# A WKV, memory-attention and MLP layer with seven-product Winograd matmuls

A Trainium2 kernel in Tile, and a series of changes to it. Each change is traced through the code, then its result is given.

The kernel runs one layer over 1024 positions in two blocks of 512: input projections, a chunked WKV recurrence, a merge, attention over 256 memory rows, and a squared-ReLU MLP. Python generators stand for streams; `Scheduler.run` interleaves them by a model of engine times and by keys in `done`, and so fixes the order in which instructions are issued, while the framework adds the semaphores from tile accesses. fp32 operands are split into `hi` and `lo` parts, and three matmuls per product accumulate in PSUM banks tagged `g`, `s`, `c` and `y`. The MLP replaces eight half-size products by seven; `w_sums` builds the weight sums 5, 7, 6 and 3 in DRAM scratch with plain copies from SP and accumulating DMAs from POOL. `w_loads` holds the loads of those sums by `w_key`, and `unit_out` and `sums` form the operands of the second matmul.

## The inputs

The reference program's inputs, by name, type and shape:

~~~text
x: float32 [1, 1024, 1024]
mem: float32 [1, 256, 1024]
norm_mix: float32 [1, 1024]
w_in: float32 [1, 1024, 5408]
b_gate: float32 [1, 2048]
mu_shift: float32 [1, 1824]
w0: float32 [1, 512]
w_lora_w: float32 [1, 64, 512]
a0: float32 [1, 512]
w_lora_a: float32 [1, 64, 512]
w_lora_g: float32 [1, 160, 512]
k_k: float32 [1, 512]
k_a: float32 [1, 512]
r_k: float32 [1, 8, 64]
ln_x_w: float32 [1, 512]
ln_x_b: float32 [1, 512]
conv_w: float32 [1, 3, 1, 512]
w_proj_a: float32 [1, 512, 1024]
w_proj_b: float32 [1, 512, 1024]
w_out_mix: float32 [1, 1024, 1024]
norm_xattn: float32 [1, 1024]
norm_mem: float32 [1, 1024]
w_q: float32 [1, 1024, 1024]
w_kv: float32 [1, 1024, 2048]
w_xo: float32 [1, 1024, 1024]
norm_mlp: float32 [1, 1024]
w_up: float32 [1, 1024, 4096]
w_down: float32 [1, 4096, 1024]
norm_final: float32 [1024]
~~~

## The kernel

This version passes the check below. Parts that the changes do not touch are left out, as marked.

~~~python
import math
from contextlib import ExitStack
import concourse.bass as bass
import concourse.tile as tile
from concourse import mybir
from concourse.masks import make_identity
from concourse._compat import with_exitstack
F32 = mybir.dt.float32
F32R = mybir.dt.float32r
AF = mybir.ActivationFunctionType
ALU = mybir.AluOpType
AX = mybir.AxisListType
PSUM = bass.MemoryType.PSUM
DRAM = bass.MemoryType.DRAM
P = 128
D = 1024
S = 1024
NB = 2
TB = 512
KD = D // P
C = 64
NCH = TB // C
HC = 512
NMEM = 256
DFF = 4096
RMS_EPS = 1e-6
LN_EPS = 64e-5
KAPPA = math.exp(-0.5)
OFF_R, OFF_K, OFF_V = 0, 512, 1024
OFF_WA, OFF_GD, OFF_CB, OFF_CC, OFF_CX, OFF_GA = 1536, 1664, 1824, 2336, 2848, 3360
VEC_ROWS = [
# ... lines 32 to 34 left out
class Scheduler:
    def __init__(self, nc):
        self.nc = nc
        self.free = {"PE": 0.0, "DVE": 0.0, "ACT": 0.0, "POOL": 0.0, "SP": 0.0, "DMA": 0.0, "LD": 0.0}
        self.writes, self.reads, self.base, self.end = {}, {}, {}, {}
        self.side = []
        self.cold = 10
        self.mode = (128, 128)
        self.port = {"DVE": [], "POOL": []}
    @staticmethod
    def size(ap):
        n = 1
        for d in ap.shape[1:]:
            n *= d
        return n
    @staticmethod
    def key(ap):
        return getattr(ap, "tensor", ap).name
    def cost(self, eng, meth, aps):
        n = self.size(aps[0])
        psum = any(self.key(a).startswith("ps") for a in aps)
        if eng == "ACT":
            return (0.05 if psum else 0.093) + (0.093 if len(aps) > 2 else 0.0) + n / 1200
        if eng == "DVE":
            if meth == "reciprocal":
# ... lines 60 to 99 left out
    def proxies(self):
        return (Proxy(self, "PE", self.nc.tensor), Proxy(self, "ACT", self.nc.scalar),
                Proxy(self, "DVE", self.nc.vector), Proxy(self, "POOL", self.nc.gpsimd),
                Proxy(self, "SP", self.nc.sync))
# ... lines 104 to 117 left out
    def over(a, b):
        return a[0] < b[1] and b[0] < a[1] and a[2] < b[3] and b[2] < a[3]
    def written(self, ap, eng=None):
        k, r = self.key(ap), self.region(ap)
        t = self.base.get(k, 0.0)
        for q, end, lat, e in self.writes.get(k, ()):
            if self.over(q, r) and not e == eng == "PE":
                t = max(t, end if e == eng != "POOL" else end + lat)
        return t
    def read(self, ap):
        k, r = self.key(ap), self.region(ap)
        return max([0.0] + [end for q, end in self.reads.get(k, ()) if self.over(q, r)])
# ... lines 130 to 159 left out
    def shared(self, eng, st, end):
        other = self.port["POOL" if eng == "DVE" else "DVE"]
        old = self.now() - 20.0
        other[:] = [x for x in other if x[1] > old]
        end += sum(max(0.0, min(e, end) - max(s, st)) for s, e in other)
        self.port[eng].append((st, end))
        return end
    def now(self):
        return self.free["PE"]
    def need(self, *tiles):
        return max(self.written(t) for t in tiles) + 0.7
    def pace(self, eng, slack=0.3):
        return self.free[eng] - slack
    def spawn(self, gen, first=False):
        c = [gen, 0.0]
        if first:
            self.side.insert(0, c)
        else:
            self.side.append(c)
        return c
    def is_ready(self, c):
        return c[1]() if callable(c[1]) else c[1] <= self.now()
    def step(self, c):
        try:
            w = next(c[0])
            c[1] = self.now() if w is None else w
            return True
        except StopIteration:
            return False
    def run(self, main):
        m = [main, 0.0]
        live = True
        while live or self.side:
# ... lines 193 to 197 left out
            else:
# ... lines 199 to 202 left out
                assert w, "no stream can go on"
                self.free["PE"] = max(self.free["PE"], min(w))
class Proxy:
    def __init__(self, sch, name, eng):
        self.sch, self.name, self.eng = sch, name, eng
    def __getattr__(self, meth):
        fn = getattr(self.eng, meth)
        def call(*args, **kw):
            aps = [a for a in list(args) + [v for k, v in kw.items() if k != "accum_out"] if hasattr(a, "shape")]
            outs = [aps[0]] + ([kw["accum_out"]] if kw.get("accum_out") is not None else [])
            self.sch.note(self.name, "pow" if kw.get("op") == ALU.pow else meth, outs, aps[1:])
            return fn(*args, **kw)
        return call
# ... lines 216 to 221 left out
):
    nc = tc.nc
    sch = Scheduler(nc)
    PE, ACT, DVE, POOL, SP = sch.proxies()
    ctx.enter_context(tc.manual_schedule())
    ap = ctx.enter_context(tc.tile_pool(name="ap", bufs=1))
    bp = ctx.enter_context(tc.tile_pool(name="bp", bufs=1))
    cp = ctx.enter_context(tc.tile_pool(name="cp", bufs=1))
    sp = ctx.enter_context(tc.tile_pool(name="sp", bufs=1))
    pp = ctx.enter_context(tc.tile_pool(name="pp", bufs=1, space=PSUM))
    dp = ctx.enter_context(tc.tile_pool(name="dp", bufs=1, space=DRAM))
    uid = [0]
    def nm(s):
        uid[0] += 1
        return f"{s}_{uid[0]}"
    LIVE_P, SPARE = 28, 4
    BUFS = {"H": 44, "wr": 2, "wh": 2, "wl": 2, "st": 4, "sh": 2, "ex": 2, "sm": 10, "s1": 4, "s2": 2,
            "g": 3, "s": 2, "c": 2, "y": 1}
    FIRST = ("gmix", "ones1", "mhalf", "bd1")
    BIG = ("H", "wr", "wh", "wl", "st")
    slots = {}
    def slot(tag, t):
        q = slots.setdefault(tag, [])
        if len(q) == BUFS[tag]:
            old = min(q, key=lambda u: sch.end.get(u, 0.0))
            q.remove(old)
            sch.base[sch.key(t)] = sch.end.get(old, 0.0)
        q.append(sch.key(t))
        return t
    def sb(tag, shape, dt=F32):
        t = "H" if tag in ("P", "wr+", "wh+", "wl+") else tag
        if t in BIG:
            return slot(t, bp.tile(shape, dt, tag=t, name=nm(tag), bufs=BUFS[t]))
        return slot(t, sp.tile(shape, dt, tag=t, name=nm(tag), bufs=BUFS[t]))
    def ps(tag, shape):
        return slot(tag, pp.tile(shape, F32, tag=tag, name=nm("ps" + tag), bufs=BUFS[tag]))
    held = {"n": 4}
    def hold(shape, dt=F32):
        held["n"] += 1
        return sb("P", shape, dt)
    def drop(n):
        held["n"] -= n
    def const(shape, name, dt=F32):
        return (ap if name in FIRST else cp).tile(shape, dt, tag=name, name=name)
    def scratch(shape, name):
        return dp.tile(shape, F32, tag=name, name=name)
    def mm(o, l, r, start=True, stop=True):
        PE.matmul(o, l, r, start=start, stop=stop)
    def blk(b):
        return slice(b * TB, (b + 1) * TB)
    need, pace = sch.need, sch.pace
    pend = {"st": 0}
    def dma(dst, src, key=None):
        names = [sch.key(dst)] + (["st"] if sch.key(src).startswith("st") else [])
        def gen():
            yield need(src, dst)
            SP.dma_start(dst, src)
            for n in names:
                pend[n] -= 1
            if key is not None:
                done.add(key)
        for n in names:
            pend[n] = pend.get(n, 0) + 1
        sch.spawn(gen(), first=True)
    def quiet():
        while sch.free["DMA"] > sch.now() + 1.0:
            yield sch.free["DMA"] - 1.0
    def settled(*ds):
        return lambda: all(pend.get(sch.key(d), 0) == 0 for d in ds)
    evs = {"n": 0}
    def room():
        return pend["st"] < 2 and evs["n"] < 2
# ... lines 294 to 300 left out
    def w_cols(w, c0, k0=0, n=P):
        return [(w[k0:k0 + D, c0:c0 + n].rearrange("(k p) n -> p k n", p=P), 0, KD)], [P, KD, n]
    def w_pair(wa, wb, c0):
        return [(w[:, c0:c0 + P].rearrange("(k p) n -> p k n", p=P), 4 * i, 4 * i + 4) for i, w in enumerate((wa, wb))], \
            [P, KD, P]
    def w_wide(w, k0, c0):
        return [(w[k0:k0 + 512, c0:c0 + 256].rearrange("(k p) n -> p k n", p=P), 0, 4)], [P, 4, 256]
    def w_half(w, t, half):
        n = w.shape[1] // 2
        rows = w.rearrange("(k t p) n -> t k p n", t=2, p=P) if w.shape[0] == D else \
            w.rearrange("(t k p) n -> t k p n", t=2, p=P)
        return rows[t][:, :, half * n:(half + 1) * n]
    ws = {"raw": 0, "split": 0, "made": 0, "closed": 0, "next": 0, "live": 0, "raws": {}, "tiles": {}}
    w_key = {}
    def w_raw(i):
        raw = ws["raws"][i] = sb("wr+" if i > first_mlp and i % 4 > 1 else "wr", wlist[i][1])
        ws["live"] += 1
        return raw
    def w_load(i, raw):
        for src, k0, k1 in wlist[i][0]:
            SP.dma_start(raw[:, k0:k1, :], src)
        ws["raw"] += 1
    def w_loads():
        for i in range(2, len(wlist)):
            if i < first_mlp:
                yield lambda: i < ws["split"] + 2
            else:
                yield lambda: ws["live"] + 1 <= BUFS["wr"] + 2
            if i in w_key:
                yield until(*w_key[i])
            raw = w_raw(i)
            yield need(raw) - 0.3
            w_load(i, raw)
    def w_sums():
        yield until(*[("xd", b, k) for b in range(NB) for k in range(KD)])
        def put(dst, src):
            yield from quiet()
            yield need(dst, src)
            SP.dma_start(dst, src)
        def add(dst, src):
            yield need(dst) + 1.0
            POOL.dma_start(dst, src, accum_op=ALU.add)
        for w, sums, key, n in ((w_up[0], d_su, "su", 1), (w_down[0], d_s, "s", 2)):
            a11, a21, a12, a22 = (w_half(w, t, half) for t in range(2) for half in range(2))
            for q in range(w.shape[0] // (2 * n * P)):
                ks = slice(q * n, (q + 1) * n)
                s5, s7, s6, s3 = (sums[p][ks] for p in (5, 7, 6, 3))
                yield from put(s5, a21[ks])
                yield from put(s7, a11[ks])
                yield from add(s5, a22[ks])
                yield from add(s7, a21[ks])
                yield from put(s6, s5)
                yield from add(s6, a11[ks])
                yield from put(s3, s6)
                yield from add(s3, a12[ks])
                yield need(s3)
                done.add((key, q))
    def w_made(hi, lo):
        ws["tiles"][ws["made"]] = (hi, lo)
        ws["made"] += 1
    def w_splits():
        for i in range(len(wlist)):
            yield lambda: i < ws["raw"]
            raw = ws["raws"].pop(i)
            yield lambda: ws["made"] < ws["closed"] + (2 if i < first_mlp else 3)
            yield need(raw) - 0.2
            if wlist[i][1][2] == 32:
                hi = sb("wh", [P, KD, 64], F32R)
                ACT.activation(hi[:, :, 0:32], raw[:], AF.Copy)
                yield need(hi[:, :, 0:32]) - 0.3
                DVE.tensor_tensor(hi[:, :, 32:64], raw[:], hi[:, :, 0:32].bitcast(F32), op=ALU.subtract)
                w_made(hi, None)
                ws["split"] += 1
                ws["live"] -= 1
                continue
            more = "+" if i > first_mlp and ws["made"] % 3 == 2 else ""
            hi = sb("wh" + more, wlist[i][1], F32R)
            lo = sb("wl" + more, wlist[i][1], F32R)
            n = wlist[i][1][1]
            parts = 4 if i < 2 or i - 1 in light or i in light else 1
            for q in range(parts):
                ks = slice(q * n // parts, (q + 1) * n // parts)
                ACT.activation(hi[:, ks], raw[:, ks], AF.Copy)
            for q in range(parts):
                ks = slice(q * n // parts, (q + 1) * n // parts)
                yield need(hi[:, ks]) - 0.3
                (POOL if i < 2 else DVE).tensor_tensor(lo[:, ks], raw[:, ks], hi[:, ks].bitcast(F32), op=ALU.subtract)
            w_made(hi, lo)
            ws["split"] += 1
            ws["live"] -= 1
    def w_take(out_):
        i = ws["next"]
        ws["next"] += 1
        yield lambda: i in ws["tiles"]
        out_.append(ws["tiles"].pop(i))
    def w_close():
        ws["closed"] += 1
    win = w_in[0]
    def job_off(kind, i):
        return {"r": OFF_R, "k": OFF_K, "v": OFF_V, "wa": OFF_WA, "gd": OFF_GD, "cb": OFF_CB,
                "cc": OFF_CC, "cx": OFF_CX, "ga": OFF_GA, "gb": OFF_GA + D}[kind] + i * P
    PROJ = [("wa", 0), ("k", 0), ("r", 0), ("v", 0), ("k", 1), ("r", 1), ("v", 1), ("k", 2), ("gd", 0), ("gd", 1),
# ... lines 403 to 405 left out
    PROJ += [("gb", i) for i in range(8)] + [("ga", i) for i in range(8)]
    wlist += [w_cols(win, job_off(k, i), n=32 if (k, i) == ("gd", 1) else P) for k, i in PROJ]
    MIX = [("k", i) for i in range(8)] + [("v", i) for i in range(4)] + [("m", i) for i in range(8)]
    for k, n in MIX:
        if k != "m":
            light.update(range(len(wlist), len(wlist) + (2 if k == "v" else 1)))
        if k == "k":
            wlist.append(w_cols(w_kv[0], n * P))
# ... lines 414 to 419 left out
    NP_ = DFF // (2 * P)
    DOWN = (1, 2, 6, 5, 7, 3, 4)
    first_mlp = len(wlist)
    d_su = {p: scratch([KD // 2, P, DFF // 2], f"d_su{p}") for p in (5, 7, 6, 3)}
    d_s = {p: scratch([NP_, P, D // 2], f"d_s{p}") for p in (5, 7, 6, 3)}
    for i in range(NP_):
        cs = slice(i * P, (i + 1) * P)
        for m, pair in enumerate((((0, 0), (1, 0)), (6, 5), (7, 3), ((1, 1),))):
            srcs = [d_su[q] if q in d_su else w_half(w_up[0], *q) for q in pair]
            if m in (1, 2):
                w_key[len(wlist)] = [("su", q) for q in range(4)]
            wlist.append(([(src[:, :, cs].rearrange("k p n -> p k n"), 4 * e, 4 * e + 4) for e, src in enumerate(srcs)],
                          [P, 4 * len(pair), P]))
    for p in DOWN:
        for j in range(4):
            for kh in range(2):
                if p in d_s:
                    w_key[len(wlist)] = [("s", 4 * kh + q) for q in range(4)]
                src = d_s[p] if p in d_s else w_half(w_down[0], *{1: (0, 0), 2: (1, 0), 4: (1, 1)}[p])
                src = src[kh * KD:(kh + 1) * KD, :, j * P:(j + 1) * P].rearrange("k p n -> p k n")
# ... lines 440 to 475 left out
    def vc(name, i=0):
        c = vcol[name] + i
        return vec[:, c:c + 1]
    def vspan(name):
        n = dict(VEC_ROWS)[name]
        return vec[:, vcol[name]:vcol[name] + n]
# ... lines 482 to 486 left out
    def derived(name, src, mul, add=None):
        t = const([P, dict(VEC_ROWS)[src]], name)
        if add is None:
            POOL.tensor_scalar(t[:], vspan(src), mul, None, op0=ALU.mult)
        else:
            POOL.tensor_scalar(t[:], vspan(src), mul, add, op0=ALU.mult, op1=ALU.add)
        return t
# ... lines 494 to 550 left out
    def until(*keys):
        return lambda: all(k in done for k in keys)
    def split(hi, lo, src, hi_eng=None, lo_eng=None):
        if hi_eng is DVE:
            DVE.tensor_copy(hi, src)
        else:
            ACT.activation(hi, src, AF.Copy)
        (lo_eng or DVE).tensor_tensor(lo, src, hi.bitcast(F32), op=ALU.subtract)
    def mm3(o, wh, wl, xh, xl, start, stop):
        mm(o, wh, xh, start, False)
        mm(o, wh, xl, False, False)
        mm(o, wl, xh, False, stop)
    def mm3y(o, wh, wl, xh, xl, start, stop):
        mm(o, wh, xh, start, False)
        yield
        mm(o, wh, xl, False, False)
        yield
        mm(o, wl, xh, False, stop)
        yield
    def two(t):
        return [t[:, blk(b)] for b in range(NB)]
    def gemm_cross(jobs, xh, xl, evac, key):
        ws_ = []
        for i, b in ((0, 0), (1, 0), (0, 1), (1, 1)):
            if len(ws_) == i:
                yield from w_take(ws_)
            wh, wl = ws_[i]
# ... lines 578 to 589 left out
    def gemm(jobs, xh, xl, evac, key=None, scale=None, pair=1):
        def finish(t, b, o):
            if scale is not None:
                yield until((scale, b))
            yield room
            evac(t, b, o)
        group = pair
        while jobs:
            now, jobs = jobs[:group], jobs[group:]
            ws_ = []
            for t in now:
                yield from w_take(ws_)
            for b in range(NB):
                os_ = [ps(t, [P, TB]) for t in (("g", "y") if group == 2 and b else ("g", "g"))[:group]]
                yield need(*os_)
                for k in range(KD):
                    if key is not None:
                        yield until((key, b, k))
                    for (wh, wl), o in zip(ws_, os_):
# ... lines 609 to 620 left out
                        yield from mm3y(o[:], wh[:, k, :], wl[:, k, :], xh[k][b], xl[k][b], k == 0, k == KD - 1)
                if b == NB - 1:
                    for _ in now:
                        w_close()
# ... lines 625 to 627 left out
    PRODUCTS = ((1, "g", 0, 0), (2, "c", 0, 1), (6, "g", 1, 0), (5, "s", 1, 1), (7, "g", 2, 0), (3, "s", 2, 1),
                (4, "g", 3, 0))
    LAST_OF_TILE = (2, 5, 3, 4)
    AB = 4
    lh = {"n": 0, "raw": 0}
    def take_h(n=1):
        yield lambda: lh["n"] + n + AB + SPARE <= BUFS["H"]
        lh["n"] += n
    def give_h(n=1):
        lh["n"] -= n
    def up_products(ops, hook):
        for i in range(NP_):
            banks, wt, tmp = {}, [], {}
            if i == NP_ - 1:
                done.add(("up", "last"))
            for p, tag, w, half in PRODUCTS:
                if w == len(wt):
                    yield from w_take(wt)
                wh, wl = wt[w]
                first = tag not in banks
                if first:
                    banks[tag] = ps(tag, [P, TB])
# ... lines 650 to 680 left out
        def make(p, k, src, *keys):
            yield until(*keys)
            yield from take_h()
            t = ops[p, k] = sb("P", [P, 2, TB], F32R)
            yield need(src, t)
            yield from split_unit(t, src, p)
            done.add(("up", p, k))
# ... lines 688 to 718 left out
    def rstd_of(ss, n, scale, eps):
        m = sb("sm", [P, 8])
        DVE.tensor_scalar(m[:, :n], ss, scale, eps, op0=ALU.mult, op1=ALU.add)
        r = sb("sm", [P, 8])
        POOL.tensor_tensor(r[:, :n], m[:, :n], mhalf[:, :n], op=ALU.pow)
        return r
    def over_partitions(r, dst, tag="s"):
        yield need(r)
        o = ps(tag, [P, TB])
        yield need(o)
        for i in range(4):
            PE.transpose(o[:, i * P:(i + 1) * P], r[:, i:i + 1].to_broadcast([P, P]), ident[:])
        yield need(o)
        ACT.activation(dst, o[:], AF.Copy)
    def gained(hi, lo, x_, g):
        ACT.activation(hi, x_, AF.Copy, scale=g)
        DVE.scalar_tensor_tensor(lo, x_, g, hi.bitcast(F32), op0=ALU.mult, op1=ALU.subtract)
    def ss_add(acc, b, n, X, tag="ex", ts=slice(0, TB)):
        if n == 0:
            acc[b] = sb(tag, [P, TB])
            ACT.activation(acc[b][:], X, AF.Square)
        else:
            q = sb("st", [P, TB])
            ACT.activation(q[:, ts], X, AF.Square)
            DVE.tensor_tensor(acc[b][:, ts], acc[b][:, ts], q[:, ts], op=ALU.add)
    def mean_square(acc):
        o = ps("s", [P, 4])
        for i in range(4):
            mm(o[:, i:i + 1], acc[:, i * P:(i + 1) * P], ones1[:])
        return o
# ... lines 749 to 751 left out
    X = [sb("P", [P, S]) for _ in range(KD)]
# ... lines 753 to 789 left out
    def load_lora():
        yield until(("h", 1, KD - 1))
        t = sb("P", [P, 2, HC], F32R)
        for i, (name, w) in enumerate((("w", w_lora_w), ("a", w_lora_a))):
# ... lines 794 to 798 left out
            L = slice(64, 128) if i == 0 else slice(0, 64)
# ... lines 800 to 817 left out
    def shift_evac(o, b, mi, t, n=P):
# ... lines 819 to 834 left out
        return a
    def lora_side(name, parts, b, dst, fin):
        yield until(("x", 1))
        for j in range(4):
# ... lines 839 to 849 left out
    def wa_side(w2, a2, lo, b):
        def fin_w(z, o2, j):
            ACT.activation(z[:], o2[:], AF.Tanh, scale=0.5, bias=cv["hw0"][:, j:j + 1])
            DVE.tensor_scalar(z[:], z[:], 0.5, 0.5, op0=ALU.mult, op1=ALU.add)
        def fin_a(z, o2, j):
            ACT.activation(z[:], o2[:], AF.Tanh, scale=0.5, bias=cv["ha0"][:, j:j + 1])
        yield until(("lw", "wa"))
        U, L = slice(0, 64), slice(64, 128)
        yield from lora_side("w", [(lora["w"], w2), (lora["w"][U], lo[U])], b, d_sw, fin_w)
        yield from lora_side("a", [(lora["a"], a2), (lora["a"][L], lo[L])], b, d_ta, fin_a)
        drop(2)
    def gd_side(tiles, b):
        def fin(z, o2, j):
            ACT.activation(z[:], o2[:], AF.Copy)
        yield until(("lw", "g"))
        (gh, gl), xh_, xl_ = lora["g", 0], tiles[0][:, 0], tiles[0][:, 1]
        yield from lora_side("g", [(gh, xh_), (gh, xl_), (gl, xh_), (lora["g", 1][0:96], tiles[1][0:96, 0])], b, d_g, fin)
        drop(2)
    def proj_evac(t, b, o):
        g = proj_stream(t, b, o)
        evs["n"] += 1
        c = sch.spawn(g, first=True)
        if not sch.step(c):
            sch.side.remove(c)
    def proj_stream(t, b, o):
# ... lines 875 to 879 left out
        elif kind == "wa":
# ... lines 881 to 885 left out
            U, L = slice(0, 64), slice(64, 128)
# ... lines 887 to 958 left out
    HALF = (slice(0, 64), slice(64, 128))
    state = {}
    open_s = {"n": 0}
    def take_s():
        yield lambda: open_s["n"] < BUFS["s"]
        open_s["n"] += 1
    def give_s():
        open_s["n"] -= 1
    def c3(ap):
        return ap.rearrange("p (c t) -> p c t", c=NCH)
    def rows(ap, n):
        return ap.rearrange("p (o n) -> p o n", o=1).to_broadcast([64, n, ap.shape[-1]])
    def wkv_prepare(w):
# ... lines 972 to 1005 left out
        BK = sb("P", [P, NCH, 2 * C])
# ... lines 1007 to 1011 left out
        for h in range(2):
            H = HALF[h]
# ... lines 1014 to 1051 left out
        SV = sb("P", [P, NCH, 2, C])
# ... lines 1053 to 1059 left out
        for h in range(2):
            O = HALF[1 - h]
# ... lines 1062 to 1066 left out
        NT, QZ, XT = c3(nt_[:]), c3(v), c3(sw)
        w["vs"], w["NT"], w["QZ"], w["XT"] = vs_, NT, QZ, XT
        def evac_products(o, q, h):
            H, O = HALF[h], HALF[1 - h]
            c4 = slice(4 * q, 4 * q + 4)
            yield max(pace("DVE"), need(o))
            DVE.tensor_tensor(NT[H, c4, :], o[H, :, 0:C],
                              d2[H, c4].rearrange("p (c o) -> p c o", o=1).to_broadcast([64, 4, C]), op=ALU.mult)
            yield pace("DVE")
            DVE.tensor_tensor(T1[h][O, c4, :], o[O], rows(msk[O], 4), op=ALU.mult)
            yield pace("DVE")
            DVE.tensor_tensor(QZ[H, c4, :], o[H, :, C:2 * C], rows(msk[H, C:2 * C], 4), op=ALU.mult)
            give_s()
# ... lines 1080 to 1103 left out
    def wkv_relayout(w):
        dn = dp.tile([4, NCH, 32, 32], F32, tag="dn", name=nm("dn"), bufs=2)
        for h in range(2):
            for d in range(2):
                r0 = h * 64 + d * 32
                SP.dma_start(dn[d * 2 + h].rearrange("c s t -> s c t"), w["NT"][r0:r0 + 32, :, d * 32:d * 32 + 32])
        Lb = sb("P", [P, 32, 32])
        for g in range(4):
            SP.dma_start(Lb[32 * g:32 * g + 32], dn[:].rearrange("e c s t -> (e c) s t"))
        w["Lb"] = Lb
    def wkv_invert(w):
# ... lines 1115 to 1118 left out
        XN, HT = xn_[:, :, 0:32], xn_[:, :, 32:64]
# ... lines 1120 to 1133 left out
        dz = dp.tile([32, 8, 4, 32], F32, tag="dz", name=nm("dz"), bufs=2)
# ... lines 1135 to 1168 left out
    def wkv_chain(ws):
        b = ws[0]["b"]
        HW = [(h, HALF[h], i, w) for i, w in enumerate(ws) for h in range(2)]
# ... lines 1172 to 1176 left out
        Y = [ps(t, [P, NCH, C]) for t in "yc"]
        yield need(*Y)
        def acc_mm(l, r, o, start, stop=False):
            PE.matmul(o, l, r, start=start, stop=stop, skip_group_check=True)
# ... lines 1181 to 1261 left out
    ORDER = [(0, 0), (1, 0), (0, 1), (1, 1), (2, 0), (3, 0), (2, 1), (3, 1)]
    windows = {}
    def wkv_prepares():
        yield until(*[("xd", b, k) for b in range(NB) for k in range(KD)])
        for i, (j, b) in enumerate(ORDER):
            w = windows[i] = {"j": j, "b": b}
            yield until(*[(n, j, b) for n in "krvwa"])
            yield lambda: held["n"] + 7 <= LIVE_P
            held["n"] += 7
            yield from wkv_prepare(w)
            done.add(("prep", i))
    def wkv_inverts():
        for i in range(len(ORDER)):
            yield until(("prep", i))
            yield from wkv_invert(windows[i])
            drop(2)
            done.add(("win", i))
    def wkv_chains():
        yield until(*[(n, j, 1) for j in range(4) for n in "wag"])
        drop(3)
        for i in range(0, len(ORDER), 2):
            yield until(("win", i), ("win", i + 1))
            yield from wkv_chain([windows[i], windows[i + 1]])
            done.update((("chain", i), ("chain", i + 1)))
# ... lines 1286 to 1351 left out
    def merge_loads():
        yield until(("prep", 7))
        yield settled(d_ob, d_g)
        for name in "ba":
            if name == "a":
                yield until("mem")
            for k in range(4):
# ... lines 1359 to 1362 left out
                hi, lo = sb("P", [P, S], F32R), sb("P", [P, S], F32R)
                ks = slice(k * P, (k + 1) * P)
                for b in range(NB):
                    yield from quiet()
                    raw = sb("sh", [P, TB])
                    SP.dma_start(raw[:], (d_ob if name == "b" else d_y)[ks, blk(b)])
                    if name == "a":
                        gt = sb("sh", [P, TB])
                        SP.dma_start(gt[:], d_g[ks, blk(b)])
                        yield need(gt, raw)
                        POOL.tensor_tensor(raw[:], raw[:], gt[:], op=ALU.mult)
# ... lines 1374 to 1377 left out
    def gate_loads():
        yield until("proj", ("chain", len(ORDER) - 1))
        for n in range(KD):
            for name, goff in (("b", 8), ("a", 0)):
                yield lambda: thn["n"] < 4
                yield until(("tg", goff + n, 0), ("tg", goff + n, 1))
                yield from quiet()
                thn["n"] += 1
                t = sb("P", [P, S])
                SP.dma_start(t[:], d_tg[(goff + n) * P:(goff + n + 1) * P, :])
                th[name, n] = t
    def merge(n, mgh, mgl):
        w_ = []
        yield from w_take(w_)
        wh, wl = w_[0]
        for b in range(NB):
            for name, k0 in (("b", 0), ("a", 4)):
                o = ps("g", [P, TB])
                yield need(o)
                for k in range(4):
                    yield lambda: (name, k) in ol
                    yield need(wl[:, k0 + k], ol[name, k][b])
                    yield from mm3y(o[:], wh[:, k0 + k, :], wl[:, k0 + k, :], oh[name, k][b], ol[name, k][b],
                                    k == 0, k == 3)
                if b == 1 and name == "a":
                    w_close()
                yield lambda: (name, n) in th
                yield need(th[name, n])
                t = th[name, n][:, blk(b)]
                DVE.scalar_tensor_tensor(t, t, 1.0, o[:], op0=ALU.add, op1=ALU.mult)
            m = th["a", n][:, blk(b)]
            DVE.tensor_tensor(m, m, th["b", n][:, blk(b)], op=ALU.add)
            ACT.activation(mgh[n][b], m, AF.Copy, scale=0.5)
            DVE.scalar_tensor_tensor(mgl[n][b], m, 0.5, mgh[n][b].bitcast(F32), op0=ALU.mult, op1=ALU.subtract)
        thn["n"] -= 2
    def norm_side(acc, b, dst, key):
        yield need(acc[b])
        o = mean_square(acc[b])
        yield need(o)
        r = rstd_of(o[:], 4, 1.0 / D, RMS_EPS)
        yield need(r)
        dst[b] = sb("ex", [P, TB])
        yield from over_partitions(r, dst[b][:])
        done.add((key, b))
    def resid_gemm(xh_, xl_, d_old, gname, d_new, key, res, rtag, first=None):
        Xn = []
        acc, res["r"] = {}, {}
        def loads():
            yield settled(d_old)
            for n in range(KD):
                if first is not None:
                    yield until(*first(n))
                t = sb("P", [P, S])
                SP.dma_start(t[:], d_old[n * P:(n + 1) * P, :])
                Xn.append(t)
        sch.spawn(loads())
        def evac(n, b, o):
            if n == 0 and b == 0 and first is None:
                h_ = [sb(rtag, [P, S], F32R) for _ in range(KD)]
                l_ = [sb(rtag, [P, S], F32R) for _ in range(KD)]
                res["h"], res["l"] = [two(t) for t in h_], [two(t) for t in l_]
            xn = Xn[n][:, blk(b)]
            DVE.tensor_tensor(xn, o[:], xn, op=ALU.add)
            if first is None:
                gained(res["h"][n][b], res["l"][n][b], xn, vc(gname, n))
            else:
                if b == 0:
                    res["raw"].setdefault(n // 2, []).append(sb("P", [P, 2, TB]))
                ACT.activation(res["raw"][n // 2][n % 2][:, b], xn, AF.Copy, scale=vc(gname, n))
            done.add((key, b, n))
            ss_add(acc, b, n, xn)
            dma(d_new[n * P:(n + 1) * P, blk(b)], xn, (key + "x", b, n))
            if first is not None and b == 1:
                give_h()
            if n == KD - 1:
                if first is not None:
                    give_h(KD)
                sch.spawn(norm_side(acc, b, res["r"], key + "r"))
        if first is not None:
            yield from gemm_cross([0, 1], xh_, xl_, evac, "o")
        yield from gemm(list(range(KD))[0 if first is None else 2:], xh_, xl_, evac)
    qs, kvs, os_h, os_l = {}, {}, {}, {}
    att = {"tiles": 0, "probs": 0, "H": 0}
    def att_load(hd):
        kv = []
        for src in (d_kt[hd * 256:(hd + 1) * 256, :], d_vm[:, hd * 256:(hd + 1) * 256]):
            raw = sb("st", [P, 2, 256])
            SP.dma_start(raw[:], src.rearrange("(a p) n -> p a n", p=P))
            t = sb("P", [P, 2, 2, 256], F32R)
            yield need(raw) + 3.0
            split(t[:, 0], t[:, 1], raw[:])
            kv.append(t)
        kvs[hd] = kv
# ... lines 1471 to 1492 left out
    def att_out(hd, b, pr):
        vt = kvs[hd][1]
        th_, tl_ = sb("H", [P, 2, TB], F32R), sb("H", [P, 2, TB], F32R)
        for d in range(2):
# ... lines 1497 to 1505 left out
            ACT.activation(th_[:, d], o[:], AF.Copy)
            DVE.tensor_tensor(tl_[:, d], o[:], th_[:, d].bitcast(F32), op=ALU.subtract)
            os_h.setdefault(n, {})[b], os_l.setdefault(n, {})[b] = th_[:, d], tl_[:, d]
            done.add(("o", b, n))
    def att_queue():
        yield settled(d_kt, d_vm)
        yield from att_load(0)
        for hd in range(4):
            for b in range(NB):
                yield until(("q", hd, b))
                yield lambda: hd in kvs
                pt = [ps("c", [P, TB]) for _ in range(2)]
                for i in range(4):
                    yield lambda: att["tiles"] < 2
                    att["tiles"] += 1
                    sch.spawn(att_tile(hd, b, i, pt), first=True)
                yield until(*[("pt", hd, b, i) for i in range(4)])
                yield lambda: att["probs"] < 2
                att["probs"] += 1
                pr = []
                for m in range(2):
                    yield need(pt[m])
                    t = sb("P", [P, 2, TB], F32R)
                    ACT.activation(t[:, 0], pt[m][:], AF.Copy)
                    DVE.tensor_tensor(t[:, 1], pt[m][:], t[:, 0].bitcast(F32), op=ALU.subtract)
                    pr.append(t)
                sch.spawn(att_out(hd, b, pr), first=True)
                if b == 0 and hd < 3:
                    if hd > 0:
                        yield until(("o", 1, 2 * hd - 1))
                    sch.spawn(att_load(hd + 1))
    def attention(h2):
        for hd in range(4):
            if hd > 1:
                yield until(("pt", hd - 2, 1, 3))
            for b in range(NB):
                qs[hd, b] = (sb("H", [P, 2, TB], F32R), sb("H", [P, 2, TB], F32R))
            def q_evac(i, b, o):
                qh, ql = qs[hd, b]
                t = sb("st", [P, TB])
                DVE.tensor_tensor(t[:], o[:], h2["r"][b][:], op=ALU.mult)
                split(qh[:, i], ql[:, i], t[:])
                if i == 1:
                    done.add(("q", hd, b))
            yield from gemm([0, 1], h2["h"], h2["l"], q_evac, key="h2" if hd == 0 else None, scale="h2r")
    live = {"ab": 0, "out": 0}
    def final(acc, b, X3, ts):
        n0, n1 = ts.start // P, ts.stop // P
        r = None
        for i in range(n0, n1):
# ... lines 1556 to 1560 left out
            for h in range(2):
                o.append(ps("sc"[h], [P, 4, P]))
                yield need(o[h])
                for k in range(4):
                    yield need(X3[4 * h + k][:, t0:t0 + P])
                    PE.transpose(o[h][:, k, :], X3[4 * h + k][:, t0:t0 + P], ident[:])
            if r is None:
                yield need(acc[b][:, ts])
                m = ps("s", [P, 4])
                for j in range(n0, n1):
                    mm(m[:, j:j + 1], acc[b][:, j * P:(j + 1) * P], ones1[:])
                yield need(m)
                r = rstd_of(m[:, n0:n1], n1 - n0, 1.0 / D, RMS_EPS)
            for h in range(2):
                yield need(o[h], r)
                of = o[h][:].rearrange("p a b -> p (a b)")
                yf = y[:, h * 512:(h + 1) * 512]
                ri = r[:, i - n0:i - n0 + 1]
                if h:
                    ACT.activation(yf, of, AF.Copy, scale=ri)
                else:
                    DVE.tensor_scalar(yf, of, ri, None, op0=ALU.mult)
                dma(out[0, t0:t0 + P, h * 512:(h + 1) * 512], yf)
            live["out"] -= 1
    def mlp_up(h3, ops):
        r, ab = h3["r"], {}
        def keep(o):
            t = sb("sh", [P, TB])
            ACT.activation(t[:], o[:], AF.Copy)
            return t
        def unit_out(dst, src, b, i, half):
            yield until(("h3r", b), ("up", 4, 3))
            yield max(need(src, r[b]), pace("DVE"))
            DVE.scalar_tensor_tensor(dst, src, 0.0, r[b][:], op0=ALU.min if half else ALU.max, op1=ALU.mult)
            yield need(dst)
            ACT.activation(dst, dst, AF.Square)
            if (half, b) != (0, 1):
                p = {(0, 0): 1, (1, 0): 2, (1, 1): 3}[half, b]
                dma(d_t[p][i], dst, ("t", p, i))
            done.add(("u", i, half, b))
        def sums():
            for i in range(NP_):
                yield until(("u", i, 0, 0), ("u", i, 1, 1), ("u", i, 0, 1))
                a, b = ab[i]
                yield lambda: pend["st"] < 1
                t3, t2 = sb("st", [P, TB]), sb("st", [P, TB])
                yield max(need(a, b, t3), pace("DVE"))
                DVE.tensor_tensor(t3[:], b[:, 1], a[:, 1], op=ALU.subtract)
                dma(d_t[7][i], t3[:], ("t", 7, i))
                yield pace("DVE")
                DVE.tensor_tensor(a[:, 1], a[:, 0], a[:, 1], op=ALU.subtract)
                dma(d_t[5][i], a[:, 1], ("t", 5, i))
                yield max(need(a, t2), pace("DVE"))
                DVE.tensor_tensor(t2[:], b[:, 1], a[:, 1], op=ALU.add)
                dma(d_t[6][i], t2[:], ("t", 6, i))
                yield until(("u", i, 1, 0))
                yield lambda: pend["st"] < 3
                t4 = sb("st", [P, TB])
                yield max(need(b, t2, t4), pace("DVE"))
                DVE.tensor_tensor(t4[:], t2[:], b[:, 0], op=ALU.subtract)
                dma(d_t[4][i], t4[:], ("t", 4, i))
                yield until(*[("t", p, i) for p in (1, 2, 3, 5, 6, 7)])
                live["ab"] -= 1
            give_h(AB)
        def hook(i, p, o, tmp):
            if p in (1, 6, 5):
                tmp[p] = keep(o)
                return
            if p == 2:
                yield lambda: live["ab"] < 2
                live["ab"] += 1
                ab[i] = [sb("P", [P, 2, TB]) for _ in range(2)]
            half, b, other = {2: (0, 0, 1), 7: (1, 1, 5), 3: (0, 1, 6), 4: (1, 0, None)}[p]
            dst = ab[i][half][:, b]
            if other is not None:
                DVE.tensor_tensor(dst, o[:], tmp[other][:], op=ALU.add)
            sch.spawn(unit_out(dst, o[:] if other is None else dst, b, i, half), first=True)
        sch.spawn(sums())
        yield from up_products(ops, hook)
    units, un = {}, {"made": 0, "used": 0, "raw": 0}
    AHEAD, RAWS = 8, 8
    def unit_loads(raws):
        for p in DOWN:
            for m in range(NP_ // 2):
                yield until(("t", p, 2 * m), ("t", p, 2 * m + 1))
                yield lambda: un["raw"] < (RAWS if ("up", "last") in done else 4)
                un["raw"] += 1
                yield from take_h()
                raw = sb("P", [P, 2, TB])
                yield need(raw)
                SP.dma_start(raw[:], d_t[p][2 * m:2 * m + 2].rearrange("k p n -> p k n"))
                raws[p, m] = raw
    def unit_splits(raws):
# ... lines 1654 to 1668 left out
    def x3_loads():
        yield until(("up", "last"))
        yield until(*[("h3x", b, n) for b in range(NB) for n in range(KD)])
        for n in range(KD):
            if n > 1:
                yield until(("down", 1, n // 2 - 1, n % 2))
            yield from take_h()
            t = sb("P", [P, S])
            yield need(t)
            SP.dma_start(t[:], d_x3[n * P:(n + 1) * P, :])
            X3[n] = t
    def mlp_down():
        acc, full, banks = {}, {0: 0, 1: 0}, {}
        def add(j, p, o, ts):
            half, b = {1: (0, 0), 2: (0, 0), 6: (0, 1), 5: (1, 1), 7: (1, 1), 3: (0, 1), 4: (1, 0)}[p]
            m = j + 4 * half
            yield lambda: m in X3
            xn = X3[m][:, b * TB + ts.start:b * TB + ts.stop]
            if half:
                DVE.tensor_tensor(xn, xn, o[:, ts], op=ALU.subtract)
            else:
                DVE.tensor_tensor(xn, o[:, ts], xn, op=ALU.add)
            if p in (2, 7, 3, 4):
                ss_add(acc, b, 0 if b not in acc else 1, xn, "sh", ts)
                ACT.activation(xn, xn, AF.Copy, scale=vc("nfin", m))
                full[b] += ts.stop - ts.start
                if full[b] > (KD - 1) * TB:
                    sch.spawn(final(acc, b, X3, ts))
        for p in DOWN:
            for j in range(4):
                one = p in (1, 6, 7, 4)
                first = p in (1, 2, 5)
                if first:
                    banks[one, j] = ps(("ggg" "y" if one else "sscc")[j], [P, TB])
                    yield need(banks[one, j])
# ... lines 1704 to 1710 left out
                for ts in cuts:
                    for k in range(NP_):
# ... lines 1713 to 1717 left out
                        for q, (a, b) in enumerate(((h_, x_[:, 0]), (h_, x_[:, 1]), (l_, x_[:, 0]))):
                            PE.matmul(o[:, ts], a, b[:, ts], start=first and k == 0 and q == 0,
                                      stop=k == NP_ - 1 and q == 2 and p in (2, 3, 4), skip_group_check=True)
                            yield
# ... lines 1722 to 1728 left out
    def main():
# ... lines 1730 to 1753 left out
        h3 = {}
        def first(n):
            return [("o", 0, 7)] if n < 2 else [("o", 1, 7)]
        h3["raw"] = {}
        up_ops = {}
        sch.spawn(up_operands(h3["raw"], up_ops))
        yield from resid_gemm(os_h, os_l, d_x2, "nmlp", d_x3, "h3", h3, "P", first)
        raws = {}
        sch.spawn(unit_loads(raws))
# ... lines 1763 to 1767 left out
_INS = ["x", "mem", "norm_mix", "w_in", "b_gate", "mu_shift", "w0", "w_lora_w", "a0", "w_lora_a", "w_lora_g",
        "k_k", "k_a", "r_k", "ln_x_w", "ln_x_b", "conv_w", "w_proj_a", "w_proj_b", "w_out_mix", "norm_xattn",
        "norm_mem", "w_q", "w_kv", "w_xo", "norm_mlp", "w_up", "w_down", "norm_final"]
_OUTS = [((1, S, D), "float32")]
def kernel(**inputs):
# ... lines 1773 to 1779 left out
    for name in _INS:
        a = _np.ascontiguousarray(inputs[name])
        arrays[f"in_{name}_dram"] = a
        args.append(nc.dram_tensor(f"in_{name}_dram", a.shape, _mybir.dt.from_np(a.dtype), kind="ExternalInput").ap())
    for i, (shape, dtype) in enumerate(_OUTS):
        dt = _mybir.dt.from_np(_np.dtype(dtype))
        args.append(nc.dram_tensor(f"out_{i}_dram", shape, dt, kind="ExternalOutput").ap())
    with _tile.TileContext(nc) as tc:
        tile_hybrid_block(tc, *args)
    r = _run(nc, [arrays], core_ids=[0])
    got = tuple(r.results[0][f"out_{i}_dram"] for i in range(len(_OUTS)))
    return got[0]
~~~

## The check

Each version is built for the chip and then run in the instruction-level simulator with its race detector on. The run must end, and the outputs must be finite and agree with the reference within bounds. A version can fail by a data race (a PSUM bank conflict among them), a semaphore race, a deadlock, NaN or inf, wrong values, a read of memory that it has not written, or a refusal by the build. The simulator fills memory that was never written with NaN and refuses most reads of bytes that still belong to an earlier tile. Tile gives a tile its slot at its first write; tiles of one tag take their slots in the order in which the code first writes them, while other ready work may be reordered; a deadlock over slots is found when the kernel is built.

## Change 1, to the kernel above

~~~diff
--- before.py
+++ after.py
@@ -332,7 +332,7 @@
             yield need(raw) - 0.3
             w_load(i, raw)
     def w_sums():
-        yield until(*[("xd", b, k) for b in range(NB) for k in range(KD)])
+        yield until(("win", len(ORDER) - 1))
         def put(dst, src):
             yield from quiet()
             yield need(dst, src)
@@ -345,14 +345,9 @@
             for q in range(w.shape[0] // (2 * n * P)):
                 ks = slice(q * n, (q + 1) * n)
                 s5, s7, s6, s3 = (sums[p][ks] for p in (5, 7, 6, 3))
-                yield from put(s5, a21[ks])
-                yield from put(s7, a11[ks])
-                yield from add(s5, a22[ks])
-                yield from add(s7, a21[ks])
-                yield from put(s6, s5)
-                yield from add(s6, a11[ks])
-                yield from put(s3, s6)
-                yield from add(s3, a12[ks])
+                for dst, first, then in ((s5, a21, a22), (s7, a11, a21), (s6, s5, a11), (s3, s6, a12)):
+                    yield from put(dst, first if first in (s5, s6) else first[ks])
+                    yield from add(dst, then[ks])
                 yield need(s3)
                 done.add((key, q))
     def w_made(hi, lo):
@@ -1591,7 +1586,7 @@
         def unit_out(dst, src, b, i, half):
             yield until(("h3r", b), ("up", 4, 3))
             yield max(need(src, r[b]), pace("DVE"))
-            DVE.scalar_tensor_tensor(dst, src, 0.0, r[b][:], op0=ALU.min if half else ALU.max, op1=ALU.mult)
+            DVE.scalar_tensor_tensor(dst, src, 0.0, r[b][:], op0=ALU.max, op1=ALU.mult)
             yield need(dst)
             ACT.activation(dst, dst, AF.Square)
             if (half, b) != (0, 1):
~~~

The change starts `w_sums` at the last `win` key, pairs each `put` with its `add` in one loop, and makes `unit_out` use `ALU.max` for both halves. Two things are to be checked: whether each scratch sum in `w_sums` is complete before a later `put` copies it, and whether `ALU.max` in `unit_out` matches the sign with which `up_products` delivers each half.

In the loop `add(s5, a22[ks])` is written before `put(s6, s5)`, and the add into `s6` before `put(s3, s6)`. Each copy reads scratch rows that the earlier accumulate writes, and so waits for its completion. `s6` is a21+a22+a11 and `s3` adds a12: the sums are complete.

`hook` gives half 0, block 1 as bank `s` (products 5, 3) plus `tmp[6]` (products 1, 6). Half 0 is clamped by `ALU.max`, so it has its true sign. There a12 occurs only in `s3`, so operand 3 is B22, the second input half of block 1. Weight a22 occurs in `s5`, `s6` and `s3` and must cancel, so operands 5 and 6 add up to -B22.

Half 1, block 1 is products 1, 6 and 7 plus `tmp[5]`. There a22 meets exactly operands 5 and 6, hence -B22: half 1 arrives negated. `mlp_down`, built on the same sums, likewise uses `op=ALU.subtract` for `half`. With `ALU.max`, positive pre-activations of the last 2048 hidden units become zero and negative ones are squared instead, so the outputs are wrong.

Verdict: it gives wrong values.

Result: the version gave wrong values.

~~~text
output 0 (1, 1024, 1024): relative error 9.925e-01 (under 2e-2 is asked for); farthest at (0, 898, 530): 3.7079246044158936 for -1.9536364078521729
~~~

## Change 2, to the kernel above

~~~diff
--- before.py
+++ after.py
@@ -332,7 +332,7 @@
             yield need(raw) - 0.3
             w_load(i, raw)
     def w_sums():
-        yield until(*[("xd", b, k) for b in range(NB) for k in range(KD)])
+        yield until(("win", len(ORDER) - 1))
         def put(dst, src):
             yield from quiet()
             yield need(dst, src)
@@ -345,14 +345,9 @@
             for q in range(w.shape[0] // (2 * n * P)):
                 ks = slice(q * n, (q + 1) * n)
                 s5, s7, s6, s3 = (sums[p][ks] for p in (5, 7, 6, 3))
-                yield from put(s5, a21[ks])
-                yield from put(s7, a11[ks])
-                yield from add(s5, a22[ks])
-                yield from add(s7, a21[ks])
-                yield from put(s6, s5)
-                yield from add(s6, a11[ks])
-                yield from put(s3, s6)
-                yield from add(s3, a12[ks])
+                for dst, first, then in ((s5, a21, a22), (s7, a11, a21), (s6, s5, a11), (s3, s6, a12)):
+                    yield from put(dst, first if first in (s5, s6) else first[ks])
+                    yield from add(dst, then[ks])
                 yield need(s3)
                 done.add((key, q))
     def w_made(hi, lo):
~~~

The change starts `w_sums` at the last `win` key and rewrites its eight transfers as a loop that follows each `put` with its `add`. Two things are to be checked: whether that key is set without needing any load that `w_key` holds for the sums, and whether `s5` and `s6` hold their full sums when they are copied into `s6` and `s3`.

`wkv_inverts` adds the key `("win", 7)` after `("prep", 7)`, and `wkv_prepares` waits for the `xd` keys, the projection keys of "krvwa" and the count `held`. Projection weights stand in `wlist` below `first_mlp`, where `w_loads` waits for `i < ws["split"] + 2`. The first index in `w_key` is `first_mlp` + 1, so every held load lies behind the weights that the window work uses. Once started, the loop makes 1024/256 = 4 slices of `w_up` and 4096/512 = 8 of `w_down`, which are the keys that `w_key` names: `su` 0 to 3 and `s` 0 to 7.

For each slice the order is put and add of `s5`, put and add of `s7`, `put(s6, s5)`, its add, `put(s3, s6)`, its add. The page "DMA: Bandwidth & Descriptors" of the Trainium skill gives the completion semaphore as the order between dependent DMAs, and each copy waits so for the accumulate into its source. `s6` starts from a21+a22 and `s3` from a21+a22+a11. The key is added after the last add is issued, so the loads read four full sums.

Verdict: it passes the check.

Result: the version passed the check.

## Change 3, on top of change 2

This one passes the check and is taken as given; a later change starts from it.

~~~diff
--- before.py
+++ after.py
@@ -1406,7 +1406,7 @@
             DVE.scalar_tensor_tensor(mgl[n][b], m, 0.5, mgh[n][b].bitcast(F32), op0=ALU.mult, op1=ALU.subtract)
         thn["n"] -= 2
     def norm_side(acc, b, dst, key):
-        yield need(acc[b])
+        yield need(acc[b]) + (6.0 if key == "h3r" else 0.0)
         o = mean_square(acc[b])
         yield need(o)
         r = rstd_of(o[:], 4, 1.0 / D, RMS_EPS)
~~~

## Change 4, on top of change 2

~~~diff
--- before.py
+++ after.py
@@ -332,7 +332,7 @@
             yield need(raw) - 0.3
             w_load(i, raw)
     def w_sums():
-        yield until(("win", len(ORDER) - 1))
+        yield until(*[("xd", b, k) for b in range(NB) for k in range(KD)])
         def put(dst, src):
             yield from quiet()
             yield need(dst, src)
~~~

The change starts `w_sums` at the `xd` keys instead of the last `win` key, keeping the loop that pairs each `put` with its `add`. Two things are to be checked: whether the transfers of `w_sums` can run beside the projection and window work without sharing storage or blocking it, and whether each accumulating `POOL.dma_start` is ordered after the `put` into the same scratch rows.

`w_sums` reads `w_up[0]` and `w_down[0]`, which are inputs, and writes `d_su` and `d_s`, eight scratch tiles with a tag each in the DRAM pool. It takes no SBUF or PSUM slot, so `held`, the `H` slots and the banks of the windows are untouched. `put` first goes through `quiet()`, which yields while `free["DMA"]` is more than 1.0 ahead of `now()`. On the queues, SP waits at `put(s6, s5)` for an accumulate issued before it, and POOL waits at an add for a put issued before it. Each of these waits points to an earlier instruction, so the projections and windows behind them are delayed but never closed into a circle.

In each trip `put(dst, ...)` comes before `add(dst, then[ks])` on the same rows. The accumulate reads and writes `dst`, so it depends on the put's write and waits for that DMA's completion semaphore; `need(dst) + 1.0` only spaces the two. `first in (s5, s6)` leaves those already sliced sums whole, while a21 and a11 are cut by `ks`. After four trips `s5`, `s7`, `s6` and `s3` are full, and only then is the key added.

Verdict: it passes the check.

Result: the version passed the check.

## Change 5, on top of change 3

~~~diff
--- before.py
+++ after.py
@@ -1603,16 +1603,16 @@
                 DVE.tensor_tensor(t3[:], b[:, 1], a[:, 1], op=ALU.subtract)
                 dma(d_t[7][i], t3[:], ("t", 7, i))
                 yield pace("DVE")
-                DVE.tensor_tensor(a[:, 1], a[:, 0], a[:, 1], op=ALU.subtract)
+                DVE.tensor_tensor(a[:, 1], a[:, 1], a[:, 0], op=ALU.subtract)
                 dma(d_t[5][i], a[:, 1], ("t", 5, i))
                 yield max(need(a, t2), pace("DVE"))
-                DVE.tensor_tensor(t2[:], b[:, 1], a[:, 1], op=ALU.add)
+                DVE.tensor_tensor(t2[:], b[:, 1], a[:, 1], op=ALU.subtract)
                 dma(d_t[6][i], t2[:], ("t", 6, i))
                 yield until(("u", i, 1, 0))
                 yield lambda: pend["st"] < 3
                 t4 = sb("st", [P, TB])
                 yield max(need(b, t2, t4), pace("DVE"))
-                DVE.tensor_tensor(t4[:], t2[:], b[:, 0], op=ALU.subtract)
+                DVE.tensor_tensor(t4[:], b[:, 0], t2[:], op=ALU.subtract)
                 dma(d_t[4][i], t4[:], ("t", 4, i))
                 yield until(*[("t", p, i) for p in (1, 2, 3, 5, 6, 7)])
                 live["ab"] -= 1
~~~

The change swaps the operands of the subtractions that feed `d_t[5]` and `d_t[4]`, and forms `t2` by subtracting `a[:, 1]` instead of adding it. Two things are to be checked: whether `t2` still equals `b[:, 1]` plus `a[:, 0]` minus the original `a[:, 1]`, and whether the signs of `d_t[5]` and `d_t[4]` agree with the weight sums and accumulations in `mlp_down`.

Let B11, B12 be `a[:, 0]`, `a[:, 1]` and B21, B22 be `b[:, 0]`, `b[:, 1]`. The new line leaves B12 - B11 in `a[:, 1]`, and `t2` is B22 - (B12 - B11) = B22 + B11 - B12. So `t2`, and with it `d_t[6]`, equals that of the version it starts from.

`d_t[4]` turns from `t2` - B21 into B21 - `t2`. B21 enters only `d_t[2]` and `d_t[4]`, and `add` sends product 2 to half 0. Product 4, with weight half `4: (1, 1)`, goes to half 1, block 0, by `DVE.tensor_tensor(xn, xn, o[:, ts], op=ALU.subtract)`. Two minus signs used to give plus W·B21; one is left. The weight sums, `add` and the path from `d_t` to the matmuls are unchanged, so nothing turns the sign back: rows 0 to 511, columns 512 to 1023 lose a term they should gain.

A second fault is `d_t[5]`, now B12 - B11 against an unchanged `d_s[5]`; it spoils both halves of block 1. Both show only when the finished output is compared, where the values are wrong.

Verdict: it gives wrong values.

Result: the version gave wrong values.

~~~text
output 0 (1, 1024, 1024): relative error 1.203e+00 (under 2e-2 is asked for); farthest at (0, 218, 869): -5.041858673095703 for 3.4120655059814453
~~~
